# A change to a kernel

A Trainium2 kernel in raw Bass. Each change is traced through the code before it is run; then its result is given, and at the end why.

## The inputs

From the reference program:

~~~python
D_MODEL = 1024
BATCH = 1
SEQ = 256
DEPTH = 2
EPS = 1e-6
NEG_INF = -1e30
FORCE_SCORE = 1e9
HEAD_DIM = 64
ATT_SCALE = HEAD_DIM ** -0.5
NSA_HEADS = 8
NSA_KV_GROUPS = 2
NSA_HPG = NSA_HEADS // NSA_KV_GROUPS
CMP_LEN = 32
CMP_STRIDE = 16
CMP_HIDDEN = 2 * HEAD_DIM
SEL_LEN = 64
SEL_TOPN = 16
WINDOW = 512
NSA_QBLOCK = 64
SB_HEADS = 8
SB_QBLOCK = 128
NSA_Q_W = NSA_HEADS * HEAD_DIM
NSA_KV_W = NSA_KV_GROUPS * HEAD_DIM
NSA_GATE_W = 3 * NSA_HEADS
SB_W = SB_HEADS * HEAD_DIM
ATT_SPLIT_W = [NSA_Q_W] + [NSA_KV_W] * 6 + [NSA_GATE_W] + [SB_W] * 3
ATT_IN_W = sum(ATT_SPLIT_W)
ATT_OUT_W = NSA_Q_W + SB_W
HGRN_EXPAND = 128
HGRN_HEADS = D_MODEL // HGRN_EXPAND
HGRN_DK = HGRN_EXPAND
HGRN_W = HGRN_HEADS * HGRN_DK
HGRN_DV = D_MODEL // HGRN_HEADS
HGRN_CHUNK = 64
REC_IN_W = 2 * HGRN_W + 2 * HGRN_HEADS * HGRN_DV
MOE_GROUPS = 4
MOE_EPG = 8
MOE_EXPERTS = MOE_GROUPS * MOE_EPG
MOE_TOPK = 2
MOE_FF = 256
N_ATT = (DEPTH + 1) // 2
N_REC = DEPTH // 2
~~~

The reference program's inputs, by name, type and shape:

~~~text
x: float32 [1, 256, 1024]
norm_mix: float32 [2, 1024]
norm_ffn: float32 [2, 1024]
att_w_in: float32 [1, 1024, 2840]
att_w_out: float32 [1, 1024, 1024]
cmp_pe_k: float32 [1, 32, 64]
cmp_w1_k: float32 [1, 2048, 128]
cmp_w2_k: float32 [1, 128, 64]
cmp_pe_v: float32 [1, 32, 64]
cmp_w1_v: float32 [1, 2048, 128]
cmp_w2_v: float32 [1, 128, 64]
rec_w_in: float32 [1, 1024, 4096]
rec_lb_logits: float32 [2, 1024]
rec_gnorm: float32 [1, 128]
rec_w_out: float32 [1, 1024, 1024]
moe_w_grp: float32 [2, 1024, 4]
moe_b_grp: float32 [2, 4]
moe_w_exp: float32 [2, 1024, 32]
moe_b_exp: float32 [2, 32]
moe_w_gate: float32 [2, 32, 1024, 256]
moe_w_up: float32 [2, 32, 1024, 256]
moe_w_down: float32 [2, 32, 256, 1024]
final_norm: float32 [1024]
~~~

## The kernel

This version passes the check below. Parts that the changes do not touch are left out, as marked.

~~~python
from contextlib import ExitStack
import concourse.bass as bass
from concourse import mybir
F32 = mybir.dt.float32
F32R = mybir.dt.float32r
I32 = mybir.dt.int32
ALU = mybir.AluOpType
ACT = mybir.ActivationFunctionType
AX = mybir.AxisListType
P = 128
T = 256
TT = T // P
D = 1024
KD = D // P
NL = 2
EPS = 1e-6
NEG = -1e30
DH = 64
NSA_H, NSA_G = 8, 2
HPG = NSA_H // NSA_G
SB_H = 8
CMP_LEN, CMP_STRIDE = 32, 16
NC = (T - CMP_LEN) // CMP_STRIDE + 1
LP = CMP_LEN // 2
GELU_A, GELU_B = 0.7978845608028654, 0.044715
RH, RK, RV, CH = 8, 128, 128, 64
NCH = T // CH
GR, EPG = 4, 8
NE = GR * EPG
FF = 256
KF = FF // P
QE = 4
CAP = P // QE
# ... lines 34 to 39 stand in the diff
assert UNITS_PER_QUAD == NU and SPARE == KD // 2
C_KC, C_VC, C_KS, C_VS, C_KW, C_VW, C_GATE, C_QB = 512, 640, 768, 896, 1024, 1152, 1280, 1304
C_KB, C_VB = C_QB + 512, C_QB + 1024
U_Q, U_KV, U_WG, U_CMP, U_QB, U_KB, U_VB, U_WO = range(8)
ATT_UNITS = 9
REC_UNITS = 10
RING_UNITS_MOE = NQ * NU - SPARE
BASE_REC = ATT_UNITS + RING_UNITS_MOE
BASE_MOE = [ATT_UNITS, BASE_REC + REC_UNITS]
BASE_LOOP = [b + 2 * NU - SPARE for b in BASE_MOE]
def ring_plan():
    n_units = BASE_MOE[1] + RING_UNITS_MOE
    slot, needed, loads = [], [], []
    last_use, count = [-1] * NU, [0] * NU
    for u in range(n_units):
        mixer = u < ATT_UNITS or BASE_REC <= u < BASE_MOE[1]
        if u in BASE_MOE:
            last_use[HI_SLOT] = u - 1
        pick = min((i for i in range(NU) if not (mixer and i == HI_SLOT)),
                   key=lambda i: (last_use[i], i == HI_SLOT, i))
        slot.append(pick)
        needed.append(last_use[pick] + 1)
        count[pick] += 1
        loads.append(count[pick])
        last_use[pick] = u
    for b in BASE_LOOP:
        for u in range(b, b + NU * (NQ - 3)):
            assert slot[u + NU] == slot[u] and needed[u + NU] == needed[u] + NU and loads[u + NU] == loads[u] + 1
        assert slot[b - 1] == slot[b + NU - 1]
    return slot, needed, loads
HI_SLOT = NU - 1
RING_SLOT, RING_NEEDED, RING_LOADS = ring_plan()
ATT_QUARTERS, REC_QUARTERS, MIX_QUARTERS = 4 * 3, 4 * 8, 4 * 2
WG = 280
HIGH_BEFORE = {"q": 0, "kv": 4, "wg": 8, "att": 9, "mix0": 21, "rec": 29, "mix1": 61}
LOW_POOL = {"att": 0, "mix0": 12, "rec": 20, "mix1": 36}
LOW_DVE = {"q": 0, "kv": 4, "wg": 8, "rec": 9}
assert HIGH_BEFORE["mix1"] == 9 + ATT_QUARTERS + MIX_QUARTERS + REC_QUARTERS
class Chain:
    def __init__(self, eng, semaphore, base=0):
        self.eng, self.semaphore, self.base, self.n = eng, semaphore, base, 0
    def __call__(self, ins):
        self.n += 1
        ins.then_inc(self.semaphore, 1)
        self.eng.wait_ge(self.semaphore, self.base + self.n)
class Arena:
    def __init__(self, tensor):
        self.tensor, self.at = tensor, 0
    def __call__(self, *shape):
        n = 1
        for s in shape:
            n *= s
        ap = self.tensor[:, self.at:self.at + n]
        self.at += n
        assert self.at <= self.tensor.shape[1], self.at
        if len(shape) == 2:
            return ap.rearrange("p (a b) -> p a b", a=shape[0])
        if len(shape) == 3:
            return ap.rearrange("p (a b c) -> p a b c", a=shape[0], b=shape[1])
        if len(shape) == 4:
            return ap.rearrange("p (a b c d) -> p a b c d", a=shape[0], b=shape[1], c=shape[2])
        return ap
def spread(ap, axis, n):
    a = ap.unsqueeze(axis)
    shape = list(a.shape)
    shape[axis] = n
    return a.broadcast_to(shape)
def hybrid_trunk(nc, x, norm_mix, norm_ffn, att_w_in, att_w_out, cmp_pe_k, cmp_w1_k, cmp_w2_k, cmp_pe_v,
                 cmp_w1_v, cmp_w2_v, rec_w_in, rec_lb_logits, rec_gnorm, rec_w_out, moe_w_grp, moe_b_grp,
                 moe_w_exp, moe_b_exp, moe_w_gate, moe_w_up, moe_w_down, final_norm, out):
    ctx = ExitStack()
    with ctx:
        address = {}
        def sb(name, shape, dt=F32):
            address[name] = (nc.sbuf_base + 31) // 32 * 32
            return ctx.enter_context(nc.sbuf_tensor(name, shape, dt))
        class Signals(dict):
            def __missing__(self, name):
                self[name] = ctx.enter_context(nc.semaphore(name))
                return self[name]
        s = Signals()
        SB_BANKS = (4, 5, 0, 1)
        ring = sb("ring", [P, NU, UW])
        h = sb("h", [P, TT, D])
        xg = sb("xg", [P, TT, D])
        xT = sb("xT", [P, KD, T])
        xg_parts = xg[:, :, :].rearrange("p t (k j) -> p t k j", k=KD)
        gain = sb("gain", [P, D])
        ident = sb("ident", [P, P])
        ones = sb("ones", [P, P])
        earlier = sb("earlier", [P, P])
        iota_slot = sb("iota_slot", [P, CAP])
        rank = sb("rank", [P, NE])
        iota_i = sb("iota_i", [P, NE], I32)
        norm_sum = sb("norm_sum", [P, 2 * NL + 1, TT])
        norm_part = sb("norm_part", [P, 2, TT, 4])
        norm_rstd = sb("norm_rstd", [P, 2 * NL + 1, TT])
        eps_col = sb("eps_col", [P, 1])
        w_route = sb("w_route", [P, KD, GR + NE])
        b_route = sb("b_route", [P, GR + NE])
        logit = sb("logit", [P, TT, GR + NE])
        route_t = sb("route_t", [P, 4, TT, NE])
        route_s = sb("route_s", [P, 16, TT])
        chosen = sb("chosen", [P, 2, TT, NE])
        member = sb("member", [P, TT, NE])
        slot_of = sb("slot_of", [P, TT, NE])
        share = sb("share", [P, TT, NE])
        weight = sb("weight", [P, 2, TT])
        passes_f = sb("passes_f", [P, PASS_MAX])
        passes = [sb(f"passes{l}", [1, 1], I32) for l in range(NL)]
        lb_rows = sb("lb_rows", [P, P])[:, :]
        gnorm = sb("gnorm", [P, RV])[:, :]
        arena_t = sb("arena", [P, 19600])
        psum = ctx.enter_context(nc.psum_tensor("psum", [P, 8, 512], F32))
        def bank(b):
            return psum[:, b, :]
# ... lines 156 to 161 stand in the diff
        vsw = a(TT, 280)
# ... lines 163 to 168 stand in the diff
        pe_rows = a(2, P)
        causal = a(2, P)
        cmp_bias = a(2)
        cmp_x = a(2, 2 * NC)
        cmp_g = a(2, 2 * NC)
        cmp_h = a(2, 2 * NC)
        hv4 = a(NSA_G, 4, 32)
        vc4 = a(NSA_G, DH)
        assert a.at >= SPARE // 2 * UW
        qbT = a(4, T)
        kbT = a(4, T)
        vb = a(TT, SB_H * DH)
        a.at = ztmp_at = (a.at + 7) // 8 * 8
        ztmp = a(3, 384)
        zt = a(3, 384)
        za = a(2, 384)
        before_query = a(P)
        later_own = a(P)
        att_front = a.at
        a.at = tail
        a.at += 8 * T
        later_all = a(P)
        ident_r_at = a.at
        a.at += P
        before_r_at = a.at
        a.at += P
        kcT = a(NC)
        cmask = a(TT, NC)
        cvis = a(TT, NC)
        cs = a(TT, NSA_H, NC)
        gates = a(TT, 3 * NSA_H)
        cstat = a(4, TT * NSA_H)
        stat = a(2, 4, HPG)
        square = qbT.rearrange("p h t -> p (h t)")
        att_end = a.at
        assert att_front <= tail, (att_front, tail)
        a = Arena(arena_t)
        rA, rD, rQ, r3 = (a(RH, T) for _ in range(4))
        rv = a(TT, D)
        rC, r1, r2 = (a(RH, T) for _ in range(3))
        assert a.at == tail
        rB = a(RH, T)
        reset = gain[:, :]
        last_state = a(RH * RV)
        states = [xT[:, 0:4, :].rearrange("p k t -> p (k t)"), xT[:, 4:8, :].rearrange("p k t -> p (k t)"),
                  last_state]
        decay = a(RH, NCH)
        lb = a(2 * RH)
        lbt = a(4, RH)
        ostat = a(3, TT * RH)
        rec_end = a.at
        koR = rB.rearrange("p h t -> p (h t)").rearrange("p (t d) -> p t d", t=TT)
        aM = rA
        o_rows = r1.rearrange("p h t -> p (h t)").rearrange("p (t d) -> p t d", t=TT)
        e_gate = rC.rearrange("p h t -> p (h t)").rearrange("p (t d) -> p t d", t=TT)
        square_rec = r2.rearrange("p h t -> p (h t)")[:, 0:D]
        def rounded(name, shape, place, at=0):
            return nc.alloc_sbuf_tensor_at(name, shape, F32R, offset=address[place] + at)
        x_hi = rounded("x_hi", [P, KD, T], "xT")
        x_lo = rounded("x_lo", [P, TT, KD, P], "xg")
        w_hi = rounded("w_hi", [P, 2, KD, 256], "ring", 4 * UW * HI_SLOT)
        w_lo = rounded("w_lo", [P, NU, KD, 512], "ring")
        q_lo = rounded("q_lo", [P, 4, KD, P], "arena", 4 * scores_at)
        wg_hi = rounded("wg_hi", [P, KD, WG], "arena", 4 * ztmp_at)
        wg_lo = rounded("wg_lo", [P, KD, WG], "ring", 4 * UW * RING_SLOT[U_WG])
        wg = ring[:, RING_SLOT[U_WG], 0:KD * WG].rearrange("p (k n) -> p k n", k=KD)
        def q_quarter(i):
            return ring[:, RING_SLOT[U_Q], :].rearrange("p (k g n) -> p k g n", k=KD, g=NSA_G)\
                [:, :, :, i * DH:(i + 1) * DH]
        def by_group(ap):
            return ap.rearrange("p k (g d) -> p k g d", g=NSA_G)
        ident_r = rounded("ident_r", [P, P], "arena", 4 * ident_r_at)
        before_r = rounded("before_r", [P, P], "arena", 4 * before_r_at)
        mix_hi = rounded("mix_hi", [P, 8, T], "arena", 4 * tail)
        mix_lo = rounded("mix_lo", [P, 8, T], "xT")
# ... lines 244 to 252 left out
        def split_low(eng, base, r, stage):
            eng.wait_ge(s["w_high"], HIGH_BEFORE[stage] + r + 1)
            on_dve = stage == "kv" or stage == "rec" and r % 2 == 0
# ... lines 256 to 258 left out
        a.at = tail
# ... lines 260 to 266 left out
        a.at = tail + RH * T
# ... lines 268 to 304 left out
        def _(sp):
# ... lines 306 to 322 left out
            assert len(plan) == ATT_UNITS
# ... lines 324 to 328 left out
            assert len(plan_rec) == REC_UNITS
# ... lines 330 to 363 left out
        def _(pool):
# ... lines 365 to 381 left out
            link(pool.memset(ident[:, :], 0.0))
            pool.affine_select(out=ident[:, :], in_=ident[:, :], compare_op=ALU.not_equal, fill=1.0, base=0,
                               pattern=[[-1, P]], channel_multiplier=1).then_inc(s["ident_done"], 1)
            pool.memset(eps_col[:, :], EPS).then_inc(s["eps_done"], 1)
            pool.memset(kv2[:, :, NSA_G, :], 0.0).then_inc(s["kv2_zero"], 1)
# ... lines 387 to 391 left out
            for dst, fill in ((cmask, NEG), (cvis, 0.0)):
                link(pool.affine_select(out=dst[:, :, :], in_=dst[:, :, :], compare_op=ALU.is_ge, fill=fill,
                                        base=1 - CMP_LEN, pattern=[[P, TT], [-CMP_STRIDE, NC]],
# ... lines 395 to 411 left out
            pool.tensor_copy(ident_r[:, :], ident[:, :]).then_inc(s["const_done"], 1)
# ... lines 413 to 424 left out
            def left(hh):
                sl = slice(4 * hh, 4 * hh + 4)
# ... lines 427 to 431 left out
            def k_out(hh):
                sl = slice(4 * hh, 4 * hh + 4)
# ... lines 434 to 436 left out
            def k_in(hh):
                sl = slice(4 * hh, 4 * hh + 4)
# ... lines 439 to 473 left out
        def _(act):
# ... lines 475 to 521 left out
            for i, pe in enumerate((cmp_pe_k, cmp_pe_v)):
                act.dma_start(pe_rows[0:LP, i, :], pe[0].rearrange("(j two) d -> j (two d)", two=2))\
# ... lines 524 to 533 left out
            def proj(n):
                act.wait_ge(s["proj_psum"], n + 1)
                src = bank(n % 2)
                if n == 0:
                    act.activation(qT[:, 0:2, :], src.rearrange("p (a t) -> p a t", a=2), ACT.Copy,
                                   scale=DH ** -0.5).then_inc(s["proj_even"], 1)
                elif n == 2:
                    last = None
                    for kv in range(2):
                        for g in range(NSA_G):
                            part = bank(0)[g * DH:(g + 1) * DH, kv * T:(kv + 1) * T]
                            act.activation(kv2[0:DH, kv, g, :], part, ACT.Copy).then_inc(s["kv2_done"], 1)
                            last = act.activation(kv2[DH:P, kv, g, 0:T - 1], part[:, 1:T], ACT.Copy)
                            if (kv, g) != (1, 1):
                                last.then_inc(s["kv2_done"], 1)
                    last.then_inc(s["proj_even"], 1)
                elif n == 4:
                    act.activation(vsw[:, 0, :], src[:, 0:280], ACT.Copy).then_inc(s["proj_even"], 1)
                elif n == 6:
                    act.activation(qbT[:, 0:2, :], src.rearrange("p (a t) -> p a t", a=2), ACT.Copy,
                                   scale=DH ** -0.5).then_inc(s["proj_even"], 1)
                elif n == 8:
                    act.activation(kbT[:, 0:2, :], src.rearrange("p (a t) -> p a t", a=2), ACT.Copy)\
                        .then_inc(s["proj_even"], 1)
                elif n == 10:
                    act.activation(vb[:, :, 0:256], src.rearrange("p (t n) -> p t n", t=TT), ACT.Copy)\
                        .then_inc(s["proj_even"], 1)
# ... lines 561 to 571 left out
            proj(0)
# ... lines 573 to 576 left out
            proj(2)
            act.wait_ge(s["cmp_inner"], 1)
            act.activation(cmp_g, cmp_g, ACT.Exp, scale=-2.0 * GELU_A).then_inc(s["cmp_exp"], 1)
            proj(4)
            act.wait_ge(s["cmp_kv"], 1)
            act.activation(kcT[0:DH, :], bank(5)[0:DH, 0:NC], ACT.Copy).then_inc(s["cmp_kv_done"], 1)
            act.activation(kcT[DH:P, :], bank(5)[0:DH, NC:2 * NC], ACT.Copy).then_inc(s["cmp_kv_done"], 1)
# ... lines 584 to 603 left out
            for u in range(8):
# ... lines 605 to 607 left out
                if n in (6, 8, 10):
                    proj(n)
# ... lines 610 to 620 left out
                act.activation(probsT[:, u % 2, 0, :], bank(2), ACT.Copy).then_inc(s["nsa_pT_even"], 1)
# ... lines 622 to 631 left out
            for g in range(NSA_G):
# ... lines 633 to 700 left out
            def log_f(hh):
                sl = slice(4 * hh, 4 * hh + 4)
# ... lines 703 to 705 left out
            def decay_exps(hh, first):
                sl = slice(4 * hh, 4 * hh + 4)
# ... lines 708 to 759 left out
            for t in range(TT):
                act.wait_ge(s["o_psum"], t + 1)
                o_ps = psum[:, 4 + 2 * t:6 + 2 * t, :].rearrange("p b n -> p (b n)")
                for hd in range(RH):
                    d = slice(hd * RV, (hd + 1) * RV)
# ... lines 765 to 773 left out
                act.activation(mix_hi[:, 4 * (b % 2):4 * (b % 2) + 4, (b // 2) * P:(b // 2 + 1) * P],
                               bank(b).rearrange("p (k t) -> p k t", k=4), ACT.Copy).then_inc(s["recT_high"], 1)
            mix_and_norm(1, before)
            experts(1)
            for t in range(TT):
                norm(4, t, square_moe)
        @block.vector
        def _(dve):
            link = Chain(dve, s["dve_chain"])
            def norm(v, t):
                dve.wait_ge(s["norm_rstd"], TT * v + t + 1)
                if v == 0:
                    dve.wait_ge(s["gain_first"], 16)
                else:
                    dve.wait_ge(s["gain_loaded"], 16 * v)
                rows, dst, g = h[:, t, :], xg[:, t, :], gain[:, :]
                if v < 2 * NL:
                    rows = rows.rearrange("p (j k) -> p j k", k=KD)
                    dst = xg_parts[:, t].rearrange("p k j -> p j k")
                    g = g.rearrange("p (j k) -> p j k", k=KD)
                dve.scalar_tensor_tensor(out=dst, in0=rows, scalar=norm_rstd[:, v, t:t + 1],
                                         in1=g, op0=ALU.mult, op1=ALU.mult)\
                    .then_inc(s["xg_done"], 1)
            def xT_half(v, t):
                dve.wait_ge(s["xT_psum"], 4 * v + 2 * t + 2)
                dve.tensor_copy((x_hi if v in (0, 2) else xT)[:, 4:8, t * P:(t + 1) * P],
                                bank(2 * t + 1).rearrange("p (k t) -> p k t", k=4)).then_inc(s["xT_back"], 1)
            def x_low(v, t):
                dve.wait_ge(s["xT_front"], TT * v + t + 1)
                dve.wait_ge(s["xT_back"], TT * v + t + 1)
                dve.tensor_tensor(x_lo[:, t], psum[:, 2 * t:2 * t + 2, :].rearrange("p b (k c) -> p (b k) c", k=4),
                                  x_hi[:, :, t * P:(t + 1) * P].bitcast(F32), ALU.subtract)\
                    .then_inc(s["x_lo_done"], 1)
            for t in range(TT):
                norm(0, t)
            xT_half(0, 0)
            x_low(0, 0)
            xT_half(0, 1)
            for i in range(4):
                dve.wait_ge(s["w_high"], i + 1)
                dve.tensor_tensor(by_group(q_lo[:, i]), q_quarter(i), by_group(quarter_hi(i).bitcast(F32)),
                                  ALU.subtract).then_inc(s["w_low_dve"], 1)
                if i == 0:
                    x_low(0, 1)
            for r in (0, 1):
                split_low(dve, U_KV, r, "kv")
            def proj(n):
                dve.wait_ge(s["proj_psum"], n + 1)
                src = bank(n % 2)
                pair = src.rearrange("p (a t) -> p a t", a=2)
                if n in (1, 7):
                    dst = (qT if n == 1 else qbT)[:, 2:4, :]
                    ins = dve.tensor_scalar(dst, pair, DH ** -0.5, None, ALU.mult)
                elif n == 3:
                    ins = dve.tensor_copy(ksw, pair)
                elif n == 5:
                    ins = dve.tensor_copy(vsw[:, 1, :], src[:, 0:280])
                elif n == 9:
                    ins = dve.tensor_copy(kbT[:, 2:4, :], pair)
                else:
                    ins = dve.tensor_copy(vb[:, :, 256:512], src.rearrange("p (t n) -> p t n", t=TT))
                ins.then_inc(s["proj_odd"], 1)
            proj(1)
            dve.wait_ge(s["pe_psum"], 1)
            dve.wait_ge(s["kv2_zero"], 1)
            dve.tensor_copy(kv2[:, :, NSA_G, 0:CMP_LEN:2], bank(5)[:, 0:2 * LP].rearrange("p (a j) -> p a j", a=2))\
                .then_inc(s["pe_done"], 1)
            for r in (2, 3):
                split_low(dve, U_KV, r, "kv")
            dve.wait_ge(s["w_high"], HIGH_BEFORE["wg"] + 1)
            dve.tensor_tensor(wg_lo[:, :, :], wg, wg_hi[:, :, :].bitcast(F32), ALU.subtract)\
# ... lines 845 to 854 stand in the diff
            dve.tensor_tensor(cmp_g, cmp_g, cmp_x, ALU.mult).then_inc(s["cmp_inner"], 1)
            dve.wait_ge(s["cmp_exp"], 1)
            link(dve.tensor_scalar(cmp_g, cmp_g, 1.0, None, ALU.add))
            link(dve.reciprocal(cmp_g, cmp_g))
            dve.wait_ge(s["const_done"], 1)
            dve.tensor_tensor(cmp_h, cmp_x, cmp_g, ALU.mult).then_inc(s["cmp_h_done"], 1)
            dve.wait_ge(s["cmp_h_done"], 1)
            for g in range(NSA_G):
                dve.tensor_copy(hv4[:, g, :, 0:NC], spread(cmp_h[:, 1, g * NC:(g + 1) * NC], 1, 4))\
                    .then_inc(s["cmp_h_done"], 1)
            proj(5)
            dve.wait_ge(s["gate_exp"], 1)
            link(dve.tensor_scalar(gates, gates, 1.0, None, ALU.add))
            link(dve.reciprocal(gates, gates))
            dve.wait_ge(s["cmp_scores"], 1)
            for t in range(TT):
                for g in range(NSA_G):
                    c = t * HPG * NC
                    link(dve.tensor_tensor(cs[:, t, g * HPG:(g + 1) * HPG], bank(4 + g)[:, c:c + HPG * NC]
                                           .rearrange("p (h c) -> p h c", h=HPG),
                                           spread(cmask[:, t, :], 1, HPG), ALU.add))
            flat = cs.rearrange("p t h c -> p (t h) c")
            link(dve.tensor_reduce(cstat[:, 0, :], flat, AX.X, ALU.max))
            dve.tensor_tensor(flat, flat, spread(cstat[:, 0, :], 2, NC), ALU.subtract)\
                .then_inc(s["cmp_shifted"], 1)
            def mask(u):
                t, nk = u // 4, P * (u // 4 + 1)
                dve.wait_ge(s["nsa_scores"], u + 1)
                if u >= 2:
                    dve.wait_ge(s["nsa_pT"], u - 1)
                src = (psum[:, 4:6, :].rearrange("p b n -> p (b n)")[:, 0:HPG * nk]
                       .rearrange("p (i k) -> p i k", i=HPG))
                if t == 0:
                    m = spread(causal[:, 1, :], 1, HPG)
                else:
                    m = spread(causal.rearrange("p a k -> p (a k)"), 1, HPG)
                v = scores[:, u % 2, :, 0:nk]
                dve.tensor_tensor(v, src, m, ALU.add).then_inc(s["nsa_masked"], 1)
                dve.wait_ge(s["nsa_masked"], u + 1)
                dve.tensor_reduce(stat[:, u % 2, 0, :], v, AX.X, ALU.max, negate=True)\
                    .then_inc(s["nsa_max"], 1)
            def scale(u):
                t, br, g, nk = u // 4, u // 2 % 2, u % 2, P * (u // 4 + 1)
                dve.wait_ge(s["nsa_exp"], HPG * (u + 1))
                link(dve.reciprocal(stat[:, u % 2, 2, :], stat[:, u % 2, 1, :]))
                c = (br + 1) * NSA_H + g * HPG
                link(dve.tensor_tensor(stat[:, u % 2, 3, :], stat[:, u % 2, 2, :], gates[:, t, c:c + HPG], ALU.mult))
                v = scores[:, u % 2, :, 0:nk]
                dve.tensor_tensor(v, v, spread(stat[:, u % 2, 3, :], 2, nk), ALU.mult)\
                    .then_inc(s["nsa_scaled"], 1)
            mask(0)
            dve.wait_ge(s["cmp_probs"], 1)
            link(dve.tensor_reduce(cstat[:, 1, :], flat, AX.X, ALU.add))
            link(dve.reciprocal(cstat[:, 2, :], cstat[:, 1, :]))
            link(dve.tensor_tensor(cstat[:, 3, :].rearrange("p (t h) -> p t h", t=TT),
                                   cstat[:, 2, :].rearrange("p (t h) -> p t h", t=TT),
                                   gates[:, :, 0:NSA_H], ALU.mult))
            link(dve.tensor_tensor(flat, flat, spread(cstat[:, 3, :], 2, NC), ALU.mult))
            for t in range(TT):
                dve.tensor_tensor(cp[:, t, :, 0:NC], cs[:, t], spread(cvis[:, t, :], 1, NSA_H), ALU.mult)\
                    .then_inc(s["cmp_p_done"], 1)
            for u in range(8):
                if u + 1 < 8:
                    mask(u + 1)
                scale(u)
                if PROJ_AT.get(u) in (7, 9, 11):
                    proj(PROJ_AT[u])
                if u >= 4:
                    dve.wait_ge(s["nsa_pT"], u + 1)
                    if u >= 6:
                        dve.wait_ge(s["nsa_pv"], u - 1)
                    dve.tensor_copy(probsT[:, u % 2, 1, :], bank(3)).then_inc(s["nsa_pT_odd"], 1)
# ... lines 927 to 948 left out
            def add_mix(l, banks):
                v = 2 * l + 1
                for m in range(4):
                    for t in range(TT):
                        c = slice(m * 256, (m + 1) * 256)
# ... lines 954 to 1085 left out
            def key(m):
# ... lines 1087 to 1090 left out
                dve.tensor_tensor(v, v, spread(lbt[:, 0, 2 * m:2 * m + 2], 2, T), ALU.mult)\
                    .then_inc(s["rec_key"], 1)
            def cumulate(hh):
                sl = slice(4 * hh, 4 * hh + 4)
# ... lines 1095 to 1103 left out
            def queries(hh):
                sl = slice(4 * hh, 4 * hh + 4)
# ... lines 1106 to 1140 left out
            for c in range(NCH - 1):
                dve.wait_ge(s["state_psum"], c + 1)
                kv = psum[:, 2 * (c % 2):2 * (c % 2) + 2, :].rearrange("p b n -> p (b n)")
                if c == 0:
                    dve.tensor_copy(states[0], kv).then_inc(s["state_done"], RH)
                else:
                    for hd in range(RH):
                        d = slice(hd * RV, (hd + 1) * RV)
                        dve.scalar_tensor_tensor(out=states[c][:, d], in0=states[c - 1][:, d],
                                                 scalar=decay[:, hd, c:c + 1], in1=kv[:, d],
# ... lines 1151 to 1153 left out
            for t in range(TT):
                dve.wait_ge(s["o_rstd"], t + 1)
                o_ps = psum[:, 4 + 2 * t:6 + 2 * t, :].rearrange("p b n -> p (b n)")
                for hd in range(RH):
                    d = slice(hd * RV, (hd + 1) * RV)
# ... lines 1159 to 1162 left out
            for b in range(4):
                dve.wait_ge(s["recT_high"], b + 1)
                part = (slice(None), slice(4 * (b % 2), 4 * (b % 2) + 4), slice(b // 2 * P, (b // 2 + 1) * P))
# ... lines 1166 to 1170 left out
        def _(pe):
# ... lines 1172 to 1174 left out
            def transposes(v, t):
                for half in range(2):
                    pe.wait_ge(s["xg_done"], TT * v + t + 1)
                    for k in range(4):
                        last = pe.transpose(bank(2 * t + half)[:, k * P:(k + 1) * P], xg_parts[:, t, 4 * half + k, :],
                                            ident[:, :])
                    last.then_inc(s["xT_psum"], 1)
            def keep_clock(n, b):
                for _ in range(n):
                    pe.matmul(bank(b)[:, 0:P], ident[:, :], ident[:, :], start=True, stop=True)
# ... lines 1185 to 1191 left out
                return r[:, 0:KD * n].rearrange("p (k n) -> p k n", k=KD)
            def tile_T(dst, lhs):
                for k in range(KD):
                    last = pe.matmul(dst, lhs(k), xT[:, k, :], start=(k == 0), stop=(k == KD - 1))
                return last
            def tile_rows(dst, t, rhs):
                for k in range(KD):
                    last = pe.matmul(dst, xT[:, k, t * P:(t + 1) * P], rhs(k), start=(k == 0), stop=(k == KD - 1))
                return last
            def three(dst, ready, a_hi, a_lo, b_hi, b_lo, a_first):
                for k in range(KD):
                    pe.matmul(dst, a_hi(k), b_hi(k), start=(k == 0), stop=False)
                    if a_first:
                        pe.matmul(dst, a_hi(k), b_lo(k), start=False, stop=False)
                    else:
                        pe.matmul(dst, a_lo(k), b_hi(k), start=False, stop=False)
                if ready is not None:
                    pe.wait_ge(*ready)
                for k in range(KD):
                    if a_first:
                        last = pe.matmul(dst, a_lo(k), b_hi(k), start=False, stop=(k == KD - 1))
                    else:
                        last = pe.matmul(dst, a_hi(k), b_lo(k), start=False, stop=(k == KD - 1))
                return last
            def proj(n):
                if n >= 2:
                    pe.wait_ge(s["proj_odd" if n % 2 else "proj_even"], (n - 2) // 2 + 1)
                b = bank(n % 2)
                if n < 4:
                    for i in range(2):
                        r = 2 * (n % 2) + i
                        pe.wait_ge(s["w_low_dve"], LOW_DVE["q" if n < 2 else "kv"] + r + 1)
                        last = three(b[:, i * T:(i + 1) * T], (s["x_lo_done"], TT) if n == 0 and i == 0 else None,
                                     lambda k: quarter_hi(r)[:, k, :],
                                     lambda k: (q_lo[:, r] if n < 2 else quarter_lo(U_KV, r))[:, k, :],
                                     lambda k: x_hi[:, k, :], lambda k: x_lo[:, :, k, :], False)
                elif n in (4, 5):
                    t = n - 4
                    pe.wait_ge(s["w_low_dve"], LOW_DVE["wg"] + 1)
                    last = three(b[:, 0:WG], None, lambda k: x_hi[:, k, t * P:(t + 1) * P],
                                 lambda k: x_lo[:, t, k, :], lambda k: wg_hi[:, k, :], lambda k: wg_lo[:, k, :], True)
                elif n in (6, 7, 8, 9):
                    for i in range(2):
                        r = 2 * (n - 6) + i
                        pe.wait_ge(s["w_low_pool"], LOW_POOL["att"] + r + 1)
                        last = three(b[:, i * T:(i + 1) * T], None,
                                     lambda k: quarter_hi(r)[:, k, :], lambda k: quarter_lo(U_QB, r)[:, k, :],
                                     lambda k: x_hi[:, k, :], lambda k: x_lo[:, :, k, :], False)
                else:
                    pe.wait_ge(s["w_low_pool"], LOW_POOL["att"] + 2 * (n - 6) + 2)
                    high, low = half_parts(U_QB, n - 6)
                    for t in range(TT):
                        last = three(b[:, t * 256:(t + 1) * 256], None, lambda k: x_hi[:, k, t * P:(t + 1) * P],
                                     lambda k: x_lo[:, t, k, :], lambda k: high[:, k, :],
                                     lambda k: low[:, k, :], True)
                last.then_inc(s["proj_psum"], 1)
            def free_units(k):
                pe.drain().then_inc(s["unit_used"], k)
            pe.wait_ge(s["x_lo_done"], 1)
            proj(0)
            proj(1)
            free_units(1)
            pe.wait_ge(s["cmp_small"], 64)
            for i in range(2):
                last = pe.transpose(bank(5)[:, i * LP:(i + 1) * LP], pe_rows[0:LP, i, :], ident[0:LP, 0:LP])
            last.then_inc(s["pe_psum"], 1)
            proj(2)
            proj(3)
            free_units(1)
            w1 = unit(U_CMP).rearrange("p (w j n) -> p w j n", w=2, n=P)
            pe.wait_ge(s["cmp_w1_rest"], 32)
# ... lines 1263 to 1285 stand in the diff
                g, i = divmod(hd, HPG)
                return qT[g * DH:(g + 1) * DH, i, t * P:(t + 1) * P]
            for t in range(TT):
                for hd in range(NSA_H):
                    g = hd // HPG
                    c = (t * HPG + hd % HPG) * NC
                    last = pe.matmul(bank(4 + g)[:, c:c + NC], q_of(hd, t), kcT[g * DH:(g + 1) * DH, :],
                                     start=True, stop=True)
            last.then_inc(s["cmp_scores"], 1)
            def nsa_scores(u):
                t, br, g, nk = u // 4, u // 2 % 2, u % 2, P * (u // 4 + 1)
                if u == 0:
                    pe.wait_ge(s["cmp_shifted"], 1)
                    pe.wait_ge(s["proj_odd"], 2)
                else:
                    pe.wait_ge(s["nsa_masked"], u)
                dst = psum[:, 4:6, :].rearrange("p b n -> p (b n)")
                for i in range(HPG):
                    last = pe.matmul(dst[:, i * nk:(i + 1) * nk], q_of(g * HPG + i, t),
                                     ksw[g * DH:(g + 1) * DH, br, 0:nk], start=True, stop=True)
                last.then_inc(s["nsa_scores"], 1)
            def nsa_T(u):
                pe.wait_ge(s["nsa_scaled"], u + 1)
                if u >= 1:
                    pe.wait_ge(s["nsa_pT_even"], u)
                if u >= 5:
                    pe.wait_ge(s["nsa_pT_odd"], u - 4)
                for kb in range(u // 4 + 1):
                    for i in range(HPG):
                        last = pe.transpose(bank(2 + kb)[:, i * P:(i + 1) * P],
                                            scores[:, u % 2, i, kb * P:(kb + 1) * P], ident[:, :])
                last.then_inc(s["nsa_pT"], 1)
            def nsa_pv(u):
                t, br, g = u // 4, u // 2 % 2, u % 2
                pe.wait_ge(s["nsa_pT_even"], u + 1)
                if u >= 4:
                    pe.wait_ge(s["nsa_pT_odd"], u - 3)
                acc = bank(6 + g).rearrange("p (a t) -> p a t", a=2)
                for kb in range(t + 1):
                    for par in range(2):
                        heads = probsT[:, u % 2, kb, :].rearrange("p (a two q) -> p a two q", two=2, q=P)
                        last = pe.matmul(acc[par * DH:(par + 1) * DH, :, t * P:(t + 1) * P],
                                         vsw[:, kb, br * P + g * DH:br * P + (g + 1) * DH], heads[:, :, par, :],
                                         start=False, stop=True, skip_group_check=True)
                last.then_inc(s["nsa_pv"], 1)
            nsa_scores(0)
            for u in range(8):
                if u + 1 < 8:
                    nsa_scores(u + 1)
                if u == 1:
                    pe.wait_ge(s["cmp_pT_done"], 1)
                    for i in range(HPG):
                        for g in range(NSA_G):
                            last = pe.matmul(bank(6 + g)[i % 2 * DH:(i % 2 + 1) * DH, i // 2 * T:(i // 2 + 1) * T],
                                             vc4[i * 32:(i + 1) * 32, g, :], pcT[i * 32:(i + 1) * 32, g, :],
                                             start=(i < 2), stop=True, skip_group_check=True)
                        if i % 2:
                            last.then_inc(s["cmp_pv"], 1)
                            pe.wait_ge(s["cmp_pv"], i // 2 + 1)
                if u >= 1:
                    nsa_pv(u - 1)
                if u in PROJ_AT:
                    proj(PROJ_AT[u])
                    if PROJ_AT[u] in (7, 9, 11):
                        free_units(1)
                if u == 0:
                    pe.wait_ge(s["cmp_p_done"], 2)
                    for g in range(NSA_G):
                        for t in range(TT):
                            last = pe.transpose(bank(5)[:, g * T + t * P:g * T + (t + 1) * P],
                                                cp[:, t, g * HPG:(g + 1) * HPG, :].rearrange("p h c -> p (h c)"),
                                                ident[:, :])
# ... lines 1358 to 1360 left out
            def sb_z(hd):
# ... lines 1362 to 1369 left out
                pe.matmul(z[:, 0:T], kbT[p0:p0 + DH, j, 0:P], qbT[p0:p0 + DH, j, :], start=True, stop=True,
                          skip_group_check=True)
                pe.matmul(z[:, T:T + P], kbT[p0:p0 + DH, j, P:T], qbT[p0:p0 + DH, j, P:T], start=False, stop=True,
# ... lines 1373 to 1378 left out
            def sb_e(hd):
                pe.wait_ge(s["sb_t"], hd + 1)
                z, t = bank(SB_BANKS[hd % 4]), zt[:, hd % 3, :]
                pe.matmul(z[:, 0:T], later_own, t[:, 0:T], start=False, stop=True, skip_group_check=True)
                pe.matmul(z[:, P:T], later_all, t[:, T:T + P], start=False, stop=True, skip_group_check=True)
                pe.matmul(z[:, T:T + P], later_own, t[:, T:T + P], start=False, stop=True, skip_group_check=True)\
                    .then_inc(s["sb_e"], 1)
            def sb_pv(hd):
# ... lines 1387 to 1391 left out
                acc = bank(2 + j // 2)[p0:p0 + DH, j % 2 * T:(j % 2 + 1) * T]
                w, p = vb[:, :, hd * DH:(hd + 1) * DH], za[:, hd % 2, :]
                pe.matmul(acc, w[:, 0, :], p[:, 0:T], start=(hd % 4 < 2), stop=True, skip_group_check=True)
                pe.matmul(acc[:, P:T], w[:, 1, :], p[:, T:T + P], start=False, stop=True, skip_group_check=True)\
# ... lines 1396 to 1409 left out
            def mix(l, base, banks, tile_ready=None):
                for m in range(4):
# ... lines 1412 to 1421 left out
                    if m % 2:
                        free_units(1)
# ... lines 1424 to 1452 left out
            def quad(l, n, before):
# ... lines 1454 to 1489 left out
                for t in range(TT):
                    pe.transpose(bank(4)[:, FF + t * P:FF + (t + 1) * P],
                                 slots_share[:, t].rearrange("p e c -> p (e c)"), ident[:, :])
                pe.wait_ge(s[f"hid{l}"], 2 * n + 2)
                for j in range(KF):
                    last = pe.transpose(bank(4)[:, j * P:(j + 1) * P], hid[:, j::KF], ident[:, :])
# ... lines 1496 to 1530 left out
            pe.transpose(bank(7)[:, 0:2 * RH], lb_rows[0:2 * RH, :], ident[0:2 * RH, 0:2 * RH])\
# ... lines 1532 to 1534 left out
            for m in range(8):
# ... lines 1536 to 1538 left out
                for i in range(2):
# ... lines 1540 to 1544 left out
                    three(b[:, i * T:(i + 1) * T], (s["x_lo_done"], 2 * TT) if r == 0 else None,
                          lambda k: quarter_hi(r)[:, k, :], lambda k: quarter_lo(BASE_REC, r)[:, k, :],
                          lambda k: x_hi[:, k, :], lambda k: x_lo[:, :, k, :], False).then_inc(s["rec_psum"], 1)
                if m % 2:
                    free_units(1)
            for m in range(8, 16):
# ... lines 1551 to 1561 left out
                if m % 2:
                    free_units(1)
# ... lines 1564 to 1566 left out
            for b in range(4):
                t, half = b // 2, b % 2
                for i in range(4):
                    last = pe.transpose(bank(b)[:, i * P:(i + 1) * P], rD[:, 4 * half + i, t * P:(t + 1) * P],
                                        ident[:, :])
# ... lines 1572 to 1582 left out
            def state(c):
# ... lines 1584 to 1586 left out
                kv = psum[:, 2 * (c % 2):2 * (c % 2) + 2, :].rearrange("p b n -> p (b n)")
                for hd in range(RH):
                    d = slice(hd * P, (hd + 1) * P)
                    last = pe.matmul(kv[:, d], koR[p0:p0 + CH, t, d], rv[p0:p0 + CH, t, d], start=True, stop=True)
# ... lines 1591 to 1597 left out
            for t in range(TT):
                pe.wait_ge(s["rec_a_masked"], 4)
                acc = psum[:, 4 + 2 * t:6 + 2 * t, :].rearrange("p b n -> p (b n)")
                for hd in range(RH):
                    d = slice(hd * P, (hd + 1) * P)
                    pe.matmul(acc[:, d], aMv[:, t * RH + hd, :], rv[:, t, d], start=(hd % 4 == 0), stop=True,
                              skip_group_check=True)
                for c in (2 * t, 2 * t + 1):
# ... lines 1606 to 1608 left out
                    for hd in range(RH):
                        d = slice(hd * P, (hd + 1) * P)
# ... lines 1611 to 1615 left out
            for b in range(4):
                t, half = b // 2, b % 2
                pe.wait_ge(s["o_done"], 4 * b + 4)
                for i in range(4):
                    d = (4 * half + i) * P
                    last = pe.transpose(bank(b)[:, i * P:(i + 1) * P], o_rows[:, t, d:d + P], ident[:, :])
# ... lines 1622 to 1624 left out
        assert max(att_end, rec_end, moe_end) <= arena_t.shape[1], (att_end, rec_end, moe_end)
# ... lines 1626 to 1628 left out
def kernel(**inputs):
# ... lines 1630 to 1638 left out
    args.append(nc.dram_tensor("out", (1, T, D), F32, kind="ExternalOutput").ap())
    hybrid_trunk(nc, *args)
    return run_bass_kernel_spmd(nc, [arrays], core_ids=[0]).results[0]["out"]
~~~

## The check

Each version is built for the chip and then run in the instruction-level simulator with its race detector on. The run must end, and the outputs must be finite and agree with the reference within bounds. A version can fail by a data race, a semaphore race, a deadlock, NaN or inf, wrong values, a read of memory that it has not written, or a refusal by the build. The simulator fills memory that was never written with NaN and refuses most reads of bytes that still belong to an earlier tile.

## Change 1, to the kernel above

~~~diff
--- before.py
+++ after.py
@@ -34,6 +34,7 @@
 NQ = NE // QE
 PASS_MAX = T // CAP
 NU = 6
+WINDOWS = 33
 UW = 4096
 SPARE = 4
 UNITS_PER_QUAD = KD // 2 + KF
@@ -156,6 +157,7 @@
         spare = arena_t[:, 0:SPARE * UW].rearrange("p (s w) -> p s w", s=SPARE)
         tail = SPARE * UW
         a = Arena(arena_t)
+        assert WINDOWS == NSA_G * T // CMP_STRIDE + 1 and T // CMP_STRIDE == NC + 1
         qT = a(4, T)
         kv2 = a(2, NSA_G + 1, T)
         ksw = a(2, T)
@@ -163,6 +165,7 @@
         scores_at = a.at
         scores = a(2, HPG, T)
         probsT = a(2, TT, 512)
+        cmp_rows = probsT[:, 0, 0, 0:P]
         cp = a(TT, NSA_H, 32)
         pcT = a(NSA_G, T)
         w2 = a(2, DH)
@@ -845,10 +848,15 @@
                 .then_inc(s["w_low_dve"], 1)
             proj(3)
             dve.wait_ge(s["cmp_hidden"], 1)
+            for kv in range(2):
+                p = slice(64 * kv, 64 * kv + WINDOWS)
+                dve.tensor_copy(cmp_rows[p, :], bank(5)[p, 256:384]).then_inc(s["cmp_rows_done"], 1)
+            dve.wait_ge(s["cmp_turned"], 1)
             hidden = bank(4)[:, 0:P].rearrange("p (a n) -> p a n", a=2)
-            link(dve.tensor_copy(cmp_bias, hidden[:, :, NSA_G * NC]))
+            link(dve.tensor_copy(cmp_bias, hidden[:, :, WINDOWS - 1]))
             for kv in range(2):
-                link(dve.tensor_scalar(cmp_x[:, kv, :], hidden[:, kv, 0:NSA_G * NC],
+                link(dve.tensor_scalar(cmp_x[:, kv, :].rearrange("p (g c) -> p g c", g=NSA_G),
+                                       hidden[:, kv, 0:WINDOWS - 1].rearrange("p (g c) -> p g c", g=NSA_G)[:, :, 0:NC],
                                        cmp_bias[:, kv:kv + 1], None, ALU.add))
             link(dve.tensor_tensor(cmp_g, cmp_x, cmp_x, ALU.mult))
             link(dve.tensor_scalar(cmp_g, cmp_g, GELU_B, 1.0, ALU.mult, ALU.add))
@@ -1263,23 +1271,26 @@
             pe.wait_ge(s["kv2_done"], 7)
             pe.wait_ge(s["proj_even"], 2)
             pe.wait_ge(s["pe_done"], 1)
-            for kv in range(2):
-                for j in range(LP):
-                    last = pe.matmul(bank(4)[:, 64 * kv:64 * kv + (NSA_G + 1) * NC]
-                                     .rearrange("p (g c) -> p g c", g=NSA_G + 1),
-                                     w1[:, kv, j, :],
-                                     kv2[:, kv, :, 2 * j:2 * j + CMP_STRIDE * (NC - 1) + 1:CMP_STRIDE],
-                                     start=(j == 0), stop=(j == LP - 1))
+            for j in range(LP):
+                for kv in range(2):
+                    last = pe.matmul(bank(5)[64 * kv:64 * kv + WINDOWS, 256:384],
+                                     kv2[:, kv].rearrange("p g t -> p (g t)")[:, 2 * j:2 * j + NSA_G * T + 1:CMP_STRIDE],
+                                     w1[:, kv, j, :], start=(j == 0), stop=(j == LP - 1))
             last.then_inc(s["cmp_hidden"], 1)
             proj(4)
+            pe.wait_ge(s["cmp_rows_done"], 2)
+            for kv in range(2):
+                p = slice(64 * kv, 64 * kv + WINDOWS)
+                last = pe.transpose(bank(4)[:, p], cmp_rows[p, :], ident[p, p])
+            last.then_inc(s["cmp_turned"], 1)
+            proj(5)
+            free_units(2)
             pe.wait_ge(s["cmp_h_done"], 3)
             pe.matmul(bank(5)[0:DH, 0:2 * NC], w2[:, 0, :], cmp_h[:, 0, :], start=True, stop=True)
             for g in range(NSA_G):
                 last = pe.matmul(bank(5)[:, 64 + g * DH:64 + (g + 1) * DH],
                                  hv4[:, g, :, :].rearrange("p a c -> p (a c)"), w2[:, 1, :], start=True, stop=True)
             last.then_inc(s["cmp_kv"], 1)
-            proj(5)
-            free_units(2)
             pe.wait_ge(s["cmp_kv_done"], 3)
             pe.wait_ge(s["proj_odd"], 1)
             def q_of(hd, t):
~~~

### Trace

1. The diff, hunk by hunk.
   - `WINDOWS = 33` is a new constant.
   - An assert ties it to `NSA_G * T // CMP_STRIDE + 1` and `NC + 1`.
   - `cmp_rows = probsT[:, 0, 0, 0:P]` is a view of existing arena bytes, 128 floats per partition.
   - DVE: two `tensor_copy` from `bank(5)[p, 256:384]` to `cmp_rows[p, :]`, semaphore `cmp_rows_done`, then a wait on `cmp_turned`. `hidden` is still bank 4, with bias column 32 and 2x15 windows picked from 32.
   - PE: the hidden matmuls swap operands and go to bank 5, partitions 0..32 and 64..96, with `j` outer and `kv` inner. Two transposes go from `cmp_rows` to bank 4, incrementing `cmp_turned`. `proj(5)` and `free_units(2)` move ahead of the `cmp_h_done` wait.

2. Constants. `NC = (256-32)//16+1 = 15`, `T // CMP_STRIDE = 16 = NC + 1`, and `2*256//16+1 = 33`. Both parts of the assert hold.

3. Which windows are read? `kv2[:, kv]` flattened has 3*256 = 768 columns. The slice `2*j : 2*j+513 : 16` yields 33 columns. For j=0 they are 0, 16, ..., 512; for j=8 they are 16..528; for j=15 they are 30..542. Nothing exceeds 767. Windows 0..15 belong to group 0, 16..31 to group 1, and 32 to the position rows. Window 15 at j=8 reads column 256, which is group 1, so it is a mixed window. Window 31 at j=8 reads column 512, also mixed. Both must be discarded (step 7).

4. Are all those columns written? ACT fills `kv2[DH:P, kv, g, 0:T - 1]`, leaving column 255 of the upper half unwritten. Every index `2j + 16w` is even, so 255 and 511 are never read. Group 2 is set by `pool.memset(kv2[:, :, NSA_G, :], 0.0)`, and DVE waits `kv2_zero` before its copy into columns 0:32:2 of it. PE waits `pe_done`, `kv2_done` 7 and `proj_even` 2. No NaN enters.

5. Output shape and accumulation groups. The stationary operand is [128, 33] and the moving operand `w1[:, kv, j, :]` is [128, 128], so the output is [33, 128] at start partition 0 or 64. Does `start=True` for kv=1 erase the kv=0 partial sum, now that the groups interleave? The Trainium skill's PSUM page says a first matmul clears the bank over only the 32-partition quadrants written. Rows 0..32 take quadrants 0 and 1; rows 64..96 take quadrants 2 and 3. They are disjoint, so the groups are independent. The two are different column tiles over the full K=128, so there is one row tile only. The values are sound. The earlier content of bank 5, columns 0:32, was read by DVE before `pe_done`.

6. `cmp_rows` aliasing. `q_lo` starts at `scores_at` with 4*8*128 = 4096 words; `scores` takes 2048 and `probsT` 2048, so `cmp_rows` lies over the end of `q_lo`. Who still reads `q_lo`? Only `proj(0)` and `proj(1)` on PE, issued before the matmul that raises `cmp_hidden`; matmuls complete in program order. DVE waits `cmp_hidden` 1 before writing. The later ACT write into `probsT[:, 0, 0, :]` follows transposes that come after the `cmp_rows` reads on PE. This suspicion closes.

7. DVE reading of `hidden`. It is [P, 2, 64]; column `WINDOWS - 1` = 32 is the position window. `hidden[:, kv, 0:32]` splits into 2x16 and `[:, :, 0:NC]` keeps 15 of each, dropping windows 15 and 31 of step 3. The output `cmp_x[:, kv, :]` has 30 = 2x15. The shapes agree, and columns 33..63 are not read. One PSUM input per instruction is legal.

8. Waits around the moved block. PE needs `cmp_rows_done` 2; DVE gives two increments after `cmp_hidden`. DVE needs `cmp_turned` 1; PE gives it after `proj(4)`, which needs `proj_even` 2, given by ACT's `proj(2)` before ACT waits `cmp_inner`. PE `proj(5)` needs `proj_odd` 2 and `LOW_DVE["wg"] + 1`; DVE passes both before the hidden wait. Then PE waits `cmp_h_done` 3, which needs only DVE and ACT steps already unblocked. There is no cycle. `free_units(2)` drains PE after the last `w1` and `wg` reads, so an earlier release is safe on PE's side.

9. Bank 5 against the DVE copies: PE runs `proj(4)` in bank 0 meanwhile, and its next bank 5 write waits `cmp_h_done` 3, which follows both copies on DVE. Bank 4 is read by DVE after `cmp_turned`, while PE writes bank 1 in `proj(5)`. The cross-engine side closes.

10. The two transposes against each other:
   `p = slice(64 * kv, 64 * kv + WINDOWS)`
   `last = pe.transpose(bank(4)[:, p], cmp_rows[p, :], ident[p, p])`
   - kv=0: the inputs are on partitions 0..32. K=33 does not fit one 32-row strip, so the row tile is 64 rows from 0. The output is [128, 33], columns 0..32 of bank 4, all four quadrants.
   - kv=1: the inputs are on partitions 64..96, a 64-row tile from row 64. The output is columns 64..96 of bank 4, again all four quadrants.
   `ident[p, p]` is a correct 33x33 identity in both cases, so each alone is right.

   Does anything separate them? The loop has no wait or drain between its trips; the only increment is on `last`, after kv=1. The Trainium skill's TensorE page says tiles in distinct row groups run concurrently, about 4 ns apart. The PSUM page says different row tiles may not access one PSUM bank at the same time, and that two such writes into one bank and quadrant raise the collision error, at 4 or more fp32 columns. Here there are 33 columns each. Disjoint columns do not help, because the collision goes by bank and quadrant. In-order completion of PE does not stop the overlap either.

11. Does other PE code avoid this pattern? In the compressed-value matmuls, `vc4[i*32:(i+1)*32]` changes row tile with `i`. There `i` = 0 and 1 go to different partition halves, and `pe.wait_ge(s["cmp_pv"], i // 2 + 1)` stands before `i` = 2 returns to the first half. The `cmp_scores` matmuls put row half `g` in `bank(4 + g)`. `nsa_scores` changes row half only after `nsa_masked`. These keep row tiles apart by quadrant, bank or wait; the new transposes have none of the three.

12. Neighbours of the pair. `proj(4)` before it uses bank 0 with K=128, and `proj(5)` after it bank 1, so only the pair itself clashes. The old form wrote bank 4 with full-height K=128 matmuls and never had two row tiles.

13. Weighing. Window arithmetic, initialisation, accumulation bits, aliasing and semaphore counts all close. The one fault is the unordered pair of transposes from row tiles 0 and 64 into bank 4, present on every schedule since nothing on PE lies between them. It comes before any value could be compared. The remaining doubt is whether the check models a clash between two writes of the same engine. The forecast is a PSUM bank conflict.

Verdict before the run: it fails with a data race (chance of passing: 10 in 100).

### Result

The version failed with a data race.

~~~text
PsumBankConflict: PSUM bank conflict (core 0): PE WRITE(psum) and the earlier PE WRITE(psum) both use PSUM bank 4, partitions 0-31, and nothing orders them: the earlier instruction is PE instruction #283 and engine PE is only synchronized with PE instructions through #258. PSUM collision: two Tensor Engine matmuls from different row tiles (stationary operands at SBUF partitions 0 and 64, tiling mode 64x128) write the same PSUM bank quadrant (partitions 0-127 and 0-127) without ordering. The PE array runs different row tiles of one tiling mode concurrently; on trn2 this is NRT error 1004 (PSUM_COLLISION) at 4 or more fp32 columns per matmul and silently wrong sums at 1-2 columns.
Prior Instruction I-2931 :  PE Matmult wait:S[cmp_rows_done]>=2 out=[dt.float32@psum_set+2048:[[4096, 128], [1, 33]]] in=[dt.float32@ident_set:[[128, 33], [1, 33]], dt.float32@arena_set+5680:[[19600, 33], [1, 128]]] start_tensor_calc=True stop_tensor_calc=True is_transpose=True tile_size=(64, 128) tile_position=(0, 0) 
Current Instruction I-2932 :  PE Matmult out=[dt.float32@psum_set+2112:[[4096, 128], [1, 33]]] in=[dt.float32@ident_set+8256:[[128, 33], [1, 33]], dt.float32@arena_set+1260080:[[19600, 33], [1, 128]]] start_tensor_calc=True stop_tensor_calc=True is_transpose=True tile_size=(64, 128) tile_position=(64, 0)  update:S[cmp_turned]++1
~~~

## Trying a fix

Step 10 found it: I-2931 and I-2932 are the `kv` = 0 and 1 transposes, tile positions (0, 0) and (64, 0), both writing bank 4. A repair must make PE wait for the first to complete before issuing the second.

~~~diff
--- before.py
+++ after.py
@@ -852,5 +852,5 @@
                 p = slice(64 * kv, 64 * kv + WINDOWS)
                 dve.tensor_copy(cmp_rows[p, :], bank(5)[p, 256:384]).then_inc(s["cmp_rows_done"], 1)
-            dve.wait_ge(s["cmp_turned"], 1)
+            dve.wait_ge(s["cmp_turned"], 2)
             hidden = bank(4)[:, 0:P].rearrange("p (a n) -> p a n", a=2)
             link(dve.tensor_copy(cmp_bias, hidden[:, :, WINDOWS - 1]))
@@ -1282,6 +1282,6 @@
             for kv in range(2):
                 p = slice(64 * kv, 64 * kv + WINDOWS)
-                last = pe.transpose(bank(4)[:, p], cmp_rows[p, :], ident[p, p])
-            last.then_inc(s["cmp_turned"], 1)
+                pe.transpose(bank(4)[:, p], cmp_rows[p, :], ident[p, p]).then_inc(s["cmp_turned"], 1)
+                pe.wait_ge(s["cmp_turned"], kv + 1)
             proj(5)
             free_units(2)
~~~

Each transpose now increments `cmp_turned` on completion, and PE waits for count 1 before the second, so the two row tiles cannot overlap. The second increment is ordered after that wait, so it cannot race with it. DVE must wait for 2, or it would read bank 4 too early. Neither wait depends on a later DVE step, so no cycle arises. A later fault hidden by the first, around the moved `proj(5)`, is the main doubt. Chance of passing: 88 in 100.

The patched version passed the check.

The patch passes and cures the fault, though the patched version was not run on a chip. It adds more order than needed: the second trip's wait also holds `proj(5)`, which writes bank 1. The cause's "must make PE wait" is too strong: separate banks would also do. The printed code shows no other place to mend.

## Why change 1 failed

The deciding rule is in the Trainium skill's PSUM and TensorE pages: different row tiles of one tiling mode run concurrently and may not write one bank and quadrant unordered. Before the change the hidden matmuls wrote bank 4 at full height, so from a single row tile. A chip would be harmed: at this width the message gives NRT error 1004.

The trace in hindsight. The forecast before the run was right. Step 10 decided it, and the message confirms its tile size, row tiles and bank.

Step 1, "ties it to": the assert ties `WINDOWS` to `NSA_G * T // CMP_STRIDE + 1` only; it is `T // CMP_STRIDE` that it ties to `NC + 1`.

Step 6, "lies over the end of `q_lo`": `cmp_rows` begins at word 2048 of 4096, the start of quarter 2.

Step 8, "needs only DVE and ACT steps": DVE also runs `dve.wait_ge(s["const_done"], 1)`, which Pool raises.

Step 11, "changes row half only after `nsa_masked`": `nsa_scores(0)` returns to half 0 behind `cmp_shifted`.

Step 13's doubt is settled: the check models two writes by PE. It reported nothing against the interleaved groups in bank 5, in the failing run or in that of the patched version.

To carry over. When a change gives TensorE matmuls or transposes operands that start at different partitions, work out each row tile and the bank and quadrants it writes. Two row tiles of one tiling mode meeting in one bank and quadrant need a wait or an explicit drain between them, another bank or quadrant for one of them, or a single row tile for both, such as one full-height instruction has.
